# A change to a kernel

A Trainium2 kernel in raw Bass. Each change is traced through the code before it is run; then its result is given, and at the end why.

## The inputs

From the reference program:

~~~python
D_MODEL = 1024
BATCH = 1
SEQ = 256
DEPTH = 1
DEC_BATCH = 8
DEC_SEQ = 1
PAST_LEN = 2048
PAGE_SIZE = 128
C_CONF = D_MODEL
CONF_GROUPS = 16
K_CONF = 31
D_INNER = D_MODEL
SSM_HEAD_DIM = 64
N_SSM_HEADS = D_INNER // SSM_HEAD_DIM
N_SSM_GROUPS = 4
D_STATE = 128
K_SSM = 4
CHUNK = 128
CONV_DIM = D_INNER + 2 * N_SSM_GROUPS * D_STATE
D_MIX = C_CONF + D_INNER
IN_COLS = 2 * C_CONF + D_INNER + CONV_DIM + N_SSM_HEADS
N_EXPERT_GROUPS = 4
EXPERTS_PER_GROUP = 4
N_EXPERTS = N_EXPERT_GROUPS * EXPERTS_PER_GROUP
TOP_K = 2
D_FF_EXPERT = D_MODEL // 2
PLE_DIM = 256
EPS = 1e-6
kernel_name = 'hybrid_conv_ssd_hmoe_step'
~~~

The reference program's inputs, by name, type and shape:

~~~text
x_prompt: float32 [1, 256, 1024]
x_sample: float32 [8, 1, 1024]
p_prompt: float32 [1, 1, 256, 256]
p_sample: float32 [1, 8, 1, 256]
state_conf_conv: float32 [1, 8, 30, 1024]
state_ssm_conv: float32 [1, 8, 3, 2048]
state_ssm: float32 [1, 8, 16, 64, 128]
g_mix: float32 [1, 1024]
w_in: float32 [1, 1024, 5136]
conf_dw_w: float32 [1, 31, 1024]
conf_dw_b: float32 [1, 1024]
conf_ln_g: float32 [1, 1024]
conf_ln_b: float32 [1, 1024]
ssm_conv_w: float32 [1, 4, 2048]
ssm_conv_b: float32 [1, 2048]
dt_bias: float32 [1, 16]
a_log: float32 [1, 16]
d_skip: float32 [1, 16]
ssm_norm_g: float32 [1, 1024]
w_out: float32 [1, 2048, 1024]
g_ffn: float32 [1, 1024]
w_rg: float32 [1, 1024, 4]
b_rg: float32 [1, 4]
w_re: float32 [1, 1024, 16]
b_re: float32 [1, 16]
w_gate_e: float32 [1, 16, 1024, 512]
w_up_e: float32 [1, 16, 1024, 512]
w_down_e: float32 [1, 16, 512, 1024]
g_ple: float32 [1, 1024]
w_ple_gate: float32 [1, 1024, 1024]
w_ple: float32 [1, 256, 1024]
g_final: float32 [1024]
~~~

## The kernel

This version passes the check below. Parts that the changes do not touch are left out, as marked.

~~~python
from contextlib import ExitStack
import math
import numpy as np
import concourse.bass as bass
from concourse import mybir
ALU = mybir.AluOpType
ACT = mybir.ActivationFunctionType
AX = mybir.AxisListType
F32 = mybir.dt.float32
I32 = mybir.dt.int32
P = 128
D = 1024
KD = D // P
NPR = 256
NSM = 8
T = NPR + NSM
KC = 31
KS = 4
NH = 16
HD = 64
NG = 4
NX = 16
Q = 128
NE = 16
CAP = 64
MAXQ = -(-T // CAP)
PAIRS = NE // 2
FF = 512
EPS = 1e-6
SLOT = 2048
MIXR = 3
STATES = 4
MOER = 12
AHEAD = 6
NWIN = 20
NWOUT = 8
PLE_FIRST = 5
MOE_SLOT = [8, 4, 5, 6, 7, 9, 10, 11, 3, 0, 1, 2]
W_IN_ORDER = [(c[0], int(c[1])) for c in "g0 x0 x1 g1 x2 x3 g2 g3 x4 x5 g4 g5 x6 x7 g6 g7 z0 z1 z2 z3".split()]
PE_CONV = [4, 5, 6, 7]
SEQ = [(kind, i, q) for kind, i in W_IN_ORDER[:16] for q in range(2)]
SEQ += [("c", 4, 0), ("c", 5, 0), ("z", 0, 0), ("z", 0, 1), ("c", 6, 0), ("z", 1, 0), ("c", 7, 0), ("z", 1, 1)]
SEQ += [("z", i, q) for i in (2, 3) for q in range(2)]
POS = {item: n for n, item in enumerate(SEQ)}
NFIRST = 32
NSEQ = len(SEQ)
BANK = [n % 4 if n < NFIRST - 4 else n % 2 for n in range(NSEQ)]
BEFORE = [max((m for m in range(n) if BANK[m] == BANK[n]), default=-1) for n in range(NSEQ)]
SLOT_DONE = [POS[kind, i, 1] + 1 for kind, i in W_IN_ORDER]
AFTER_ITEM = [range(34, 36), range(36, 38)] + [range(36 + i, 37 + i) for i in range(2, 8)]
Z_SILU = POS["z", 3, 0]
NORM_BANK = [None, 4, 0, 4, 5]
TOK = [(0, 128), (128, 128), (256, 8)]
PRM = {}
# ... lines 55 to 59 left out
NPRM = _at
def build(nc, xT, pT, w_in, w_dt, w_out, w_moe, w_router, b_router, w_pleg, w_ple, params, hparams,
          conf_s, ssm_s, state_s, yT, conf_p_out, ssm_p_out, h_p_out, conf_s_out, ssm_s_out, h_s_out):
    with ExitStack() as ctx:
        def sb(name, shape, dt=F32):
            return ctx.enter_context(nc.sbuf_tensor(name, shape, dt))
        def sem(name):
            return ctx.enter_context(nc.semaphore(name))
# ... lines 68 to 85 left out
        cbm = sb("cbm", [P, 2, NG, P])
        mexp = sb("mexp", [P, 2, 4, P])
        ea = sb("ea", [P, 4, P])
        prod = sb("prod", [P, 256])
        asg = sb("asg", [P, 2, 2, T])
        cdec = sb("cdec", [P, 4])
        hp = sb("hp", [NH, 2])
        hs_all = sb("hs", [P, 6, T])
        hs = hs_all[0:NH, :, :]
        htok = sb("htok", [P, 6, NH])
        chd = sb("chd", [P, KD, 16])
        dtx = sb("dtx", [P, KD, NSM])
        wdt = sb("wdt", [P, KD, NH])
        scratch = ring[:, 4:MOER, :].rearrange("p a b -> p (a b)")
        state = scratch[:, 0:4096].rearrange("p (j b n) -> p j b n", j=STATES, b=NSM)
        x4 = scratch[:, 4096:6200].rearrange("p (q i t) -> p q i t", q=2, i=4)
        outer = [scratch[:, at:at + 1024].rearrange("p (b n) -> p b n", b=NSM) for at in (8192, 9216, 6200)]
        glu_s = scratch[:, 10240:12224].rearrange("p (j k b) -> p j k b", j=KD, k=KC)
        pr_s = xraw_s[:, :, :, :].rearrange("p a b c -> p (a b c)")
        taps = ring[:, 3, :].rearrange("p (q i r m) -> p q i r m", q=2, i=4, r=8)
        tap_w = ea[:, 0, :].rearrange("p (q i r) -> p q i r", q=4, i=4)
        rest = cat[:, 13:16, :].rearrange("p a b -> p (a b)")
        last_p = rest[:, 0:NX * (KS - 1)].rearrange("p (m k) -> p m k", m=NX)
        last_s = rest[:, 48:48 + NX * (KS - 1) * NSM].rearrange("p (m k b) -> p m k b", m=NX, k=KS - 1)
        last_g = rest[:, 432:432 + KD * (KC - 1)].rearrange("p (j k) -> p j k", j=KD)
        zs = scratch[:, 12224:12224 + KD * T].rearrange("p (j n) -> p j n", j=KD)
        acs = asg[:, :, :, :].rearrange("p a b n -> p (a b n)")[:, 0:8 * Q].rearrange("p (q r n) -> p q r n", q=2, r=4)
        bc_keep = prod[0:64, 0:P]
        bc_cols = prod[:, P:P + 64]
        bbc = glu[:, :, :].rearrange("p a b -> p (a b)")[:, 0:2048].rearrange("p (q b n) -> p q b n", q=2, b=NSM)
        cbc = scratch[:, 14336:16384].rearrange("p (q b n) -> p q b n", q=2, b=NSM)
        x0 = xraw[:, :, :].rearrange("p a b -> p (a b)")
        xdt = x0[:, 0:2 * D].rearrange("p (c n) -> p c n", c=2)
        xdec = x0[:, 2 * D:4 * D].rearrange("p (c n) -> p c n", c=2)
        a0 = xbc[:, :, :].rearrange("p a b -> p (a b)")
        utok = a0[:, 0:3 * D].rearrange("p (t n) -> p t n", t=3)
        sel = a0[:, 3072:3456].rearrange("p (t n) -> p t n", t=3)
        selw = a0[:, 3456:3840].rearrange("p (t n) -> p t n", t=3)
        xgt = a0[:, 0:D]
        xg = x0[:, 0:1024].rearrange("p (c n) -> p c n", c=KD)
        ysb = x0[:, 1024:2048].rearrange("p (c n) -> p c n", c=KD)
        row1 = x0[:, 1024:2048].rearrange("p (b n) -> p b n", b=2)
        silu_e = x0[:, 2048:2560]
        hid = x0[:, 2560:3072]
        hidt = x0[:, 3072:3584].rearrange("p (k n) -> p k n", k=4)
        c0 = glu[:, :, :].rearrange("p a b -> p (a b)")
        selt = c0[:, 0:T]
        seltmp = c0[:, 384:768].rearrange("p (t n) -> p t n", t=3)
        iota_s = c0[:, 768:896]
        before = c0[:, 896:1024]
        ones = c0[:, 1024:1152]
        r0 = mexp[:, :, :, :].rearrange("p a b c -> p (a b c)")
        def small(at, *shape):
            names = ["t", "s", "e"][:len(shape)]
            n = math.prod(shape)
            return r0[:, at:at + n].rearrange(f"p ({' '.join(names)}) -> p {' '.join(names)}",
                                              **dict(zip(names[1:], shape[1:])))
# ... lines 143 to 168 left out
        glu_rows = nc.dram_tensor("glu_rows", [4, P, KC - 1 + NPR], F32, kind="Internal").ap()
        acs_rows = nc.dram_tensor("acs_rows", [NH, NPR], F32, kind="Internal").ap()
        bc_rows = nc.dram_tensor("bc_rows", [8, NSM, P], F32, kind="Internal").ap()
        u_rows = nc.dram_tensor("u_rows", [T, D], F32, kind="Internal").ap()
# ... lines 173 to 179 left out
        ps = ctx.enter_context(nc.psum_tensor("ps", [P, 8, 512], F32))
        XT = [5, 6, 2, 3]
        BC = [7, 4]
        SC = [3, 4, 7, 0]
        SC_LAST = [5, 6, 7, 2]
        flat = lambda x: x.rearrange("p a b -> p (a b)")
        tile = lambda x: x.rearrange("p (k n) -> p k n", k=4)
        ahead = [tile(flat(cat[:, 0:8, :])[:, 0:SLOT]), tile(flat(u[:, :, :])[:, 0:SLOT]), tile(a0[:, D:D + SLOT]), None]
        ahead_parts = [w_k.rearrange("p (k n) -> p k n", k=2) for w_k in w_ple_k]
        kp = lambda x: x.rearrange("p (k n) -> p k n", n=512)
        hs_part = kp(flat(hs_all[:, :, :])[:, 0:1536])
        ea_part = kp(flat(ea[:, :, :]))
        asg_part = kp(asg[:, :, :, :].rearrange("p a b n -> p (a b n)")[:, 0:1024])
        btok_part = kp(btok[:, :, :, :].rearrange("p c g n -> p (c g n)"))
        def par(name, i=0, n=None):
            a, w = PRM[name]
            return prm[:, a + i:a + i + (1 if n is None else n)]
        in_x = [sem(f"in_x{i}") for i in range(2)]
        in_small, in_conv, in_wr, in_p = [sem("in_" + n) for n in
            ("params", "conv_states", "router", "ple")]
        in_st = [sem(f"in_state{i}") for i in range(STATES)]
# ... lines 201 to 223 left out
        hrow_ready = sem("hrow_ready")
        htok_psum = sem("htok_psum")
        htok_ready = sem("htok_ready")
        xtok_psum = sem("xtok_psum")
        xtok_ready = sem("xtok_ready")
        btok_psum = sem("btok_psum")
        btok_ready = sem("btok_ready")
        last_ready = sem("last_ready")
        cb_psum = sem("cb_psum")
        cb_ready = sem("cb_ready")
        bc_psum = sem("bc_psum")
        dif_ready = sem("dif_ready")
        exp_ready = sem("exp_ready")
        ea_ready = sem("ea_ready")
        m_ready = sem("m_ready")
        ce_ready = sem("ce_ready")
        y_psum = sem("y_psum")
        st_ready = sem("st_ready")
        y_ready = sem("y_ready")
        dtx_ready = sem("dtx_ready")
        rows_kept = sem("rows_kept")
        rows_stored = sem("rows_stored")
        acs_loaded = [sem(f"acs_loaded{q}") for q in range(2)]
        b_loaded = [sem(f"b_loaded{q}") for q in range(2)]
        c_loaded = [sem(f"c_loaded{q}") for q in range(2)]
        outer_ready = sem("outer_ready")
        snew_ready = sem("snew_ready")
        y_s_ready = sem("y_s_ready")
        ycat_ready = sem("ycat_ready")
        gsq_ready = sem("gsq_ready")
        gstat = sem("gstat")
        m_out_ready = sem("m_out_ready")
        out_used = sem("out_used")
        o_psum = sem("o_psum")
        o_added = sem("o_added")
        out_conf, out_ssm_p, out_ssm_s, out_h_p, out_h_s, out_y = [sem("out_" + n) for n in
            ("conf", "ssm_p", "ssm_s", "h_p", "h_s", "y")]
        wr_ready = sem("wr_ready")
        log_psum = sem("log_psum")
        logf_ready = sem("logf_ready")
        logt_psum = sem("logt_psum")
        utok_psum = sem("utok_psum")
        utok_ready = sem("utok_ready")
        r_dve = sem("r_dve")
# ... lines 268 to 304 left out
        PLE_LOADED = [16 * (len(range(i, NWIN + NWOUT, MIXR)) + 1) for i in range(MIXR)] + [16 * 17]
# ... lines 306 to 314 left out
        def _(sp):
            def read(n):
                if n < NWIN:
                    sp.wait_ge(proj_ready, SLOT_DONE[n])
                elif n < NWIN + NWOUT // 2:
                    sp.wait_ge(out_used, n - NWIN + 1)
                else:
                    sp.wait_ge(o_psum, 2 * (n - NWIN - NWOUT // 2) + 2)
            for i in range(2):
                sp.dma_start(h[:, 4 * i:4 * i + 4, :], xT[:, 4 * i:4 * i + 4, :]).then_inc(in_x[i], 16)
            def spread_taps():
                for g in range(4):
                    n = min(8, KC - 8 * g)
                    for i in range(4):
                        w = params[32 * i:32 * i + 32, PRM["conv_w"][0]:PRM["conv_w"][0] + KD * KC]
                        w = w.rearrange("p (j k) -> p j k", j=KD)[:, PE_CONV[0]:, 8 * g:8 * g + n]
                        sp.dma_start(tap_w[32 * g:32 * g + 32, :, i, 0:n], w).then_inc(taps_loaded, 16)
            def store_glu(j):
                sp.wait_ge(glu_ready, j + 1)
                sp.dma_start(glu_rows[PE_CONV.index(j)], glu[:, j, :]).then_inc(glu_stored[PE_CONV.index(j)], 16)
            def spread_glu(j):
                q = PE_CONV.index(j)
                sp.wait_ge(glu_stored[q], 16)
                if q >= 2:
                    sp.wait_ge(proj_ready, POS["c", PE_CONV[q - 2], 0] + 1)
                else:
                    sp.wait_ge(consts, 1)
                for g in range(4):
                    n = min(NPR + 7, KC - 1 + NPR - 8 * g)
                    sp.dma_start(x4[32 * g:32 * g + 32, q % 2, :, 0:n],
                                 glu_rows[q, :, 8 * g:8 * g + n].rearrange("(i p) t -> p i t", i=4))\
                        .then_inc(x4_loaded[q % 2], 16)
# ... lines 347 to 380 left out
            def load_ahead(j):
                sp.dma_start(ahead[j], w_moe[1, j].rearrange("p (k n) -> p k n", k=4)).then_inc(ahead_loaded, 16)
            def load_part(part, j, k0, k1):
                w = w_moe[1, j][:, 512 * k0:512 * k1].rearrange("p (k n) -> p k n", n=512)
                sp.dma_start(part, w).then_inc(ahead_loaded, 16)
# ... lines 386 to 404 left out
            def load_step(pair, tiles, used):
                for j in tiles:
                    sp.wait_ge(moe_used[j], used)
                    sp.dma_start(ring[:, MOE_SLOT[j], :], w_moe[pair, j]).then_inc(moe_loaded[j], 16)
# ... lines 409 to 431 left out
        def _(pool):
# ... lines 433 to 457 left out
            def new_states(i):
                pool.wait_ge(outer_ready, i + 1)
                at = state[:, i % STATES]
                g.tensor_tensor(at, at, outer[i % 3], ALU.add).then_inc(snew_ready, 1)
                pool.wait_ge(snew_ready, i + 1)
                if 2 <= i < STATES + 2:
                    pool.wait_ge(out_h_s, 16 * i)
                    pool.wait_ge(y_s_ready, i - 1)
                    pool.dma_start(state[:, i - 2], state_s[:, STATES + i - 2]).then_inc(in_st[i - 2], 16)
                pool.dma_start(h_s_out[:, i], at).then_inc(out_h_s, 16)
            def make_taps(q):
                pool.wait_ge(taps_loaded, 16 * 16)
                if q >= 2:
                    pool.wait_ge(proj_ready, POS["c", PE_CONV[q - 2], 0] + 1)
                w = tap_w[:, q].rearrange("p i r -> p (i r)")
                g.tensor_tensor(taps[:, q % 2].rearrange("p i r m -> p (i r) m"),
                                w.unsqueeze(2).to_broadcast([P, 32, 32]), fold[:, :].unsqueeze(1).to_broadcast([P, 32, 32]),
                                ALU.mult).then_inc(taps_ready, 1)
            pool.wait_ge(in_conv, 32)
            for j in range(KD):
                if j == 2:
                    pool.wait_ge(hrow_ready, 1)
                    pool.dma_start(acs_rows[:, :], hs[:, 3, 0:NPR]).then_inc(rows_stored, 16)
                pool.wait_ge(proj_evac, POS["g", j, 1] + 1)
                g.tensor_tensor(glu[:, j, KC - 1:], asg[:, 0, j % 2, 0:NPR], asg[:, 1, j % 2, 0:NPR], ALU.mult)
# ... lines 483 to 494 left out
            def spread_b(gr):
                pool.dma_start(bbc[:, gr % 2], bc_rows[gr].unsqueeze(0).to_broadcast([P, NSM, P])).then_inc(b_loaded[gr % 2], 16)
            def spread_c(gr):
                pool.dma_start(cbc[:, gr % 2], bc_rows[NG + gr].unsqueeze(0).to_broadcast([P, NSM, P]))\
                    .then_inc(c_loaded[gr % 2], 16)
# ... lines 500 to 525 left out
            pool.wait_ge(in_wr, 16)
            g.tensor_tensor(wr[:, :, 0:20], wr[:, :, 0:20], par("g_ffn", 0, KD).unsqueeze(2).to_broadcast([P, KD, 20]),
                            ALU.mult)\
                .then_inc(wr_ready, 1)
            pool.dma_start(br, b_router.rearrange("e o -> o e").to_broadcast([P, 20])).then_inc(in_wr, 16)
            pool.wait_ge(out_h_p, 16)
            pool.dma_start(pt, pT).then_inc(in_p, 16)
# ... lines 533 to 546 left out
            def gather_rows():
                g.indirect_dma_start(out=xgt, out_offset=None, in_=u_rows[:, :],
                                     in_offset=bass.IndirectOffsetOnAxis(ap=slot_tok[:, 0:1], axis=0))\
                    .then_inc(xgt_loaded, 16)
# ... lines 551 to 559 left out
        def _(act):
            a = nc.scalar
            n_self = [0]
            def link(ins):
                n_self[0] += 1
                ins.then_inc(act_self, 1)
                act.wait_ge(act_self, n_self[0])
            act.dma_start(prm[:, :], params).then_inc(in_small, 16)
            act.dma_start(wdt[:, :, :], w_dt).then_inc(in_small, 16)
            act.dma_start(hp[:, :], hparams).then_inc(in_small, 16)
            n_warm = [0]
            def load_table(func):
                if func == ACT.Ln:
                    a.preload_act_table_set("natural_log_exp_and_others")
                    return
                a.activation(warm[:, n_warm[0]:n_warm[0] + 1], eps[:, 0:1], func)
                n_warm[0] += 1
            def square(i, c, out):
                a.activation(out[:, c, :], h[:, c, :], ACT.Square).then_inc(sq_ready, 1)
            def root(i, out=None):
                act.wait_ge(stat_ready, i)
                o = ps[:, NORM_BANK[i], 0:T]
                link(a.activation(o, o, ACT.Ln, bias=eps[:, 0:1]))
                a.activation(o if out is None else out, o, ACT.Exp, scale=-0.5).then_inc(rs_ready, 1)
            act.wait_ge(consts, 1)
            load_table(ACT.Ln)
            for c in range(KD):
                act.wait_ge(in_x[c // 4], 16)
                square(1, c, cat)
            root(1)
            act.wait_ge(dt_ready, 1)
            act.wait_ge(in_small, 48)
            a.activation(hs[:, 0, :], ps[0:NH, 7, 0:T], ACT.Identity, bias=hp[:, 0:1]).then_inc(dt_act, 1)
            act.wait_ge(dt_act, 1)
            a.activation(hs[:, 1, :], hs[:, 0, :], ACT.Abs).then_inc(dt_act, 1)
            act.wait_ge(dt_act, 2)
            a.activation(hs[:, 1, :], hs[:, 1, :], ACT.Exp, scale=-1.0).then_inc(dt_act, 1)
            a.activation(hp[:, 1:2], hp[:, 1:2], ACT.Exp).then_inc(dt_act, 1)
            def evacuate(n):
                kind, i, q = SEQ[n]
                bank = BANK[n]
                if kind == "g" and i >= 2:
                    act.wait_ge(glu_ready, i - 1)
                act.wait_ge(proj_ready, n + 1)
                if kind == "g":
                    ins = a.activation(asg[:, q, i % 2, :], ps[:, bank, 0:T], ACT.Sigmoid if q else ACT.Copy)
                elif kind == "x":
                    a.activation(xraw[:, 2 * i + q, KS - 1:], ps[:, bank, 0:NPR], ACT.Copy)
                    ins = a.activation(xraw_s[:, 2 * i + q, KS - 1, :], ps[:, bank, NPR:T], ACT.Copy)
                elif kind == "c":
                    ins = a.activation(cat[:, i, 0:NPR], ps[:, bank, 0:NPR], ACT.Identity, bias=par("conv_b", i))
                else:
                    ins = a.activation(zs[:, 2 * i + q, :], ps[:, bank, 0:T], ACT.Copy if n < Z_SILU else ACT.Silu)
                ins.then_inc(proj_evac, 1)
            act.wait_ge(pool_self, 1)
            for s in range(16):
                evacuate(2 * s)
                evacuate(2 * s + 1)
                if W_IN_ORDER[s] == ("x", 7):
                    act.wait_ge(proj_evac, POS["x", 7, 1] + 1)
                    act.wait_ge(in_conv, 32)
                    a.activation(last_p, xraw[:, :, NPR:], ACT.Copy)
                    a.activation(last_s, xraw_s[:, :, 1:, :], ACT.Copy).then_inc(last_ready, 1)
                if s == 5:
                    act.wait_ge(hrow_ready, 1)
                    for c in range(2):
                        a.activation(hs[:, 4, c * Q:(c + 1) * Q], hs[:, 3, c * Q:(c + 1) * Q], ACT.Exp, scale=-1.0,
                                     bias=hs[:, 3, (c + 1) * Q - 1:(c + 1) * Q])
                    a.activation(hs[:, 4, NPR:T], hs[:, 5, NPR:T], ACT.Exp).then_inc(dt_act, 1)
            def exp_of(i):
                act.wait_ge(dif_ready, i + 1)
                a.activation(mexp[:, i % 2, :, :], mexp[:, i % 2, :, :], ACT.Exp).then_inc(exp_ready, 1)
            def exp_carry(i):
                if i > NG:
                    act.wait_ge(y_psum, i)
                a.activation(ea[:, :, :], acs[:, i % 2], ACT.Exp).then_inc(ea_ready, 1)
            def spread(i):
                c, gr = divmod(i, NG)
                if i >= 2:
                    act.wait_ge(dif_ready, i - 1)
                    if i - 2 >= NG:
                        act.wait_ge(ea_ready, i - 2 - NG + 1)
                act.dma_start(acs[:, i % 2], acs_rows[4 * gr:4 * gr + 4, c * Q:(c + 1) * Q].unsqueeze(0).to_broadcast([P, 4, Q]))\
                    .then_inc(acs_loaded[i % 2], 16)
            def decode(i):
                if i == 0:
                    act.wait_ge(dtx_ready, 1)
                act.wait_ge(in_st[i % STATES], 16 * (i // STATES + 1))
                for b in range(NSM):
                    at = state[:, i % STATES, b, :]
                    a.activation(at, at, ACT.Copy, scale=chd[:, i, 8 + b:9 + b])
                act.wait_ge(b_loaded[i // 2 % 2], 16 * (i // 4 + 1))
                if i == 2:
                    act.wait_ge(conv_s_done, 1)
                if i >= 3:
                    act.wait_ge(snew_ready, i - 2)
                for b in range(NSM):
                    ins = a.activation(outer[i % 3][:, b, :], bbc[:, i // 2 % 2, b, :], ACT.Copy, scale=dtx[:, i, b:b + 1])
                ins.then_inc(outer_ready, 1)
            for m in range(0, NX, 2):
                act.wait_ge(xconv_done, m // 2 + 1)
                a.activation(xbc[:, m:m + 2, 0:NPR], xbc[:, m:m + 2, 0:NPR], ACT.Silu).then_inc(xbc_ready, 1)
            act.wait_ge(xconv_done, NX // 2 + 1)
            act.wait_ge(conv_done, KD - len(PE_CONV))
            a.activation(xbc[:, 0:KD, NPR:T], xbc[:, 0:KD, NPR:T], ACT.Silu)
            a.activation(bc_cols.rearrange("p (m b) -> p m b", m=8), xbc[:, KD:NX, NPR:T], ACT.Silu).then_inc(xbc_ready, 1)
            act.wait_ge(rows_stored, 16)
            act.wait_ge(glu_ready, KD)
            a.activation(last_g, glu[:, :, NPR:], ACT.Copy).then_inc(last_ready, 1)
            spread(0)
            spread(1)
            evacuate(NFIRST)
            act.wait_ge(bc_psum, 1)
            a.activation(bc_keep, ps[0:64, 4, 0:P], ACT.Copy).then_inc(rows_kept, 1)
            for c in range(2):
                act.wait_ge(btok_psum, c + 1)
                a.activation(btok[:, c, :, :], ps[:, BC[c], :].rearrange("p (g n) -> p g n", g=NG), ACT.Copy)\
                    .then_inc(btok_ready, 1)
            exp_of(0)
            spread(2)
            evacuate(NFIRST + 1)
            for i in range(2 * NG):
                if i + 1 < 2 * NG:
                    exp_of(i + 1)
                    if i + 1 >= NG:
                        exp_carry(i + 1)
                    if i + 3 < 2 * NG:
                        spread(i + 3)
                if i == 6:
                    act.wait_ge(proj_evac, Z_SILU)
                    z0 = zs[:, 0:6, :]
                    a.activation(z0, z0, ACT.Silu)
                decode(i)
                for n in AFTER_ITEM[i]:
                    evacuate(n)
            load_table(ACT.Ln)
            for gr in range(NG):
                act.wait_ge(ycat_ready, gr + 1)
                a.activation(u[:, 2 * gr:2 * gr + 2, :], cat[:, 8 + 2 * gr:10 + 2 * gr, :], ACT.Square)\
                    .then_inc(gsq_ready, 1)
            for gr in range(NG):
                act.wait_ge(gstat, gr + 1)
                o = ps[:, 3 + gr, 0:T]
                ins = a.activation(o, o, ACT.Ln, bias=eps[:, 0:1])
            link(ins)
            for gr in range(NG):
                o = ps[:, 3 + gr, 0:T]
                a.activation(o, o, ACT.Exp, scale=-0.5).then_inc(g_root, 1)
            act.wait_ge(ln_xc, 1)
            act.wait_ge(out_conf, 32)
            a.activation(glu[:, :, 0:T], cat[:, 0:8, :], ACT.Square).then_inc(ln_sq, 1)
            act.wait_ge(ln_stat, 2)
            link(a.activation(ps[:, 7, 0:T], ps[:, 7, 0:T], ACT.Ln, bias=eps[:, 0:1]))
            a.activation(ps[:, 7, 0:T], ps[:, 7, 0:T], ACT.Exp, scale=-0.5).then_inc(g_root, 1)
            load_table(ACT.Silu)
            for j in range(KD):
# ... lines 716 to 727 left out
            def keep_rows(t):
                tn = TOK[t][1]
                act.wait_ge(utok_psum, t + 1)
                a.activation(utok[0:tn, t, :].rearrange("p (b n) -> p b n", b=2), ps[0:tn, 2 + 2 * t:4 + 2 * t, :],
                             ACT.Copy, scale=rs_tok[0:tn, t:t + 1]).then_inc(utok_ready, 1)
            keep_rows(0)
            keep_rows(1)
            act.wait_ge(r_dve, 1)
            a.activation(gexp, d1[:, :, 0, :], ACT.Exp).then_inc(r_act, 1)
            keep_rows(2)
            for j in range(KD):
                if j == 2:
                    act.wait_ge(r_dve, 2)
                    a.activation(e2, t1, ACT.Exp).then_inc(r_act, 1)
                if j == PLE_FIRST:
                    act.wait_ge(row_psum, 1)
# ... lines 744 to 787 left out
        def _(pe):
            mm = nc.tensor.matmul
            tr = nc.tensor.transpose
            def mean_of(x, bank, w, n0=0, n=KD):
                for k in range(n):
                    ins = mm(ps[:, bank, 0:T], w[:, :], x[:, n0 + k, 0:T], start=(k == 0), stop=(k == n - 1))
                return ins
            def mean_of_sum(i, x, last, between=None):
                bank = NORM_BANK[i]
                pe.wait_ge(sq_sum, i - 1)
                ins = mm(ps[:, bank, 0:T], mean_k[:, :], x[:, 0, :], start=True, stop=not last)
                if between:
                    between()
                for c in last:
                    pe.wait_ge(sq_ready, KD * (i - 1) + c + 1 - (KD if i == 4 else 0))
                    ins = mm(ps[:, bank, 0:T], mean_k[:, :], x[:, c, :], start=False, stop=(c == last[-1]))
                ins.then_inc(stat_ready, 1)
            def mean_square(i, x, c):
                pe.wait_ge(sq_ready, KD * (i - 1) + c + 1)
                ins = mm(ps[:, NORM_BANK[i], 0:T], mean_k[:, :], x[:, c, :], start=(c == 0), stop=(c == KD - 1))
                if c == KD - 1:
                    ins.then_inc(stat_ready, 1)
            pe.wait_ge(consts, 1)
            for c in range(KD):
                mean_square(1, cat, c)
            pe.wait_ge(in_small, 48)
            for k in range(KD):
                pe.wait_ge(u_ready, k + 1)
# ... lines 816 to 869 left out
            for hd in range(NH):
                j, q = hd // 2, HD * (hd % 2)
                ins = mm(ps[q:q + HD, 7, P + 16 * j:P + 16 * j + 16], ident[0:NH, hd:hd + 1].to_broadcast([NH, HD]),
                         hs[:, 2:6:2, NPR:T], start=True, stop=True)
            ins.then_inc(htok_psum, 1)
            project(NFIRST)
            pe.wait_ge(xbc_ready, NX // 2 + 1)
# ... lines 877 to 906 left out
            pe.wait_ge(conv_s_done, 1)
            pe.wait_ge(ea_ready, NG)
            pe.wait_ge(dif_ready, 2 * NG)
            mean_of(cat, 7, mean_k).then_inc(ln_stat, 1)
            pe.wait_ge(rows_kept, 1)
# ... lines 912 to 916 left out
            def w_out_half(n, hf):
                s = NWIN + 4 * hf + n // 2
                pe.wait_ge(mix_loaded[s % MIXR], 16 * (s // MIXR + 1))
                wv = ring[:, s % MIXR, :].rearrange("p (k n) -> p k n", k=KD)
                for k in range(KD):
                    if n == 0:
                        pe.wait_ge(a_out_ready if hf else m_out_ready, k + 1)
                    ins = mm(ps[:, n, 0:T], wv[:, k, (n % 2) * P:(n % 2 + 1) * P], cat[:, 8 * (1 - hf) + k, :],
                             start=(hf == 0 and k == 0), stop=(hf == 1 and k == KD - 1))
                    if k == KD - 1 and n % 2 and hf == 0:
                        ins.then_inc(out_used, 1)
                return ins
# ... lines 929 to 935 left out
            def raw_logits(half):
                pe.wait_ge(o_added, 4 * half + 4)
                for b in range(4):
                    c = 4 * half + b
                    ins = mm(ps[32 * b:32 * b + 32, 1, 0:T], wr[:, c, :], h[:, c, :], start=(half == 0), stop=(half == 1))
                return ins
            for n in range(KD):
                w_out_half(n, 1).then_inc(o_psum, 1)
                if n == 5:
                    pe.wait_ge(wr_ready, 1)
                    raw_logits(0)
            mean_of_sum(2, sq2, [KD - 1], lambda: raw_logits(1).then_inc(log_psum, 1))
            def turn_tokens(t):
                t0, tn = TOK[t]
                for j in range(KD):
                    pe.wait_ge(u_ready, KD + j + 1)
                    ins = tr(ps[0:tn, 2 + 2 * t + j // 4, (j % 4) * P:(j % 4 + 1) * P], u[:, j, t0:t0 + tn], ident[:, :])
                ins.then_inc(utok_psum, 1)
# ... lines 954 to 963 left out
            def ple_rows(j):
                if j >= 2:
                    pe.wait_ge(pw_ready, j - 1)
                for k in range(2):
                    ins = mm(ps[:, 3 + j % 2, 0:T], w_ple_k[k][:, j * P:(j + 1) * P], pt[:, k, :], start=(k == 0),
                             stop=(k == 1))
                ins.then_inc(pw_psum, 1)
# ... lines 971 to 986 left out
            def slot_tokens():
                for t, (_, tn) in enumerate(TOK):
                    ins = mm(ps[:, 5, 0:1], sel[0:tn, t, :], tokid[0:tn, t:t + 1], start=(t == 0), stop=(t == 2))
                ins.then_inc(tok_psum, 1)
            def turn_rows():
                for c in range(KD):
                    ins = tr(ps[:, 5 + c // 4, (c % 4) * P:(c % 4 + 1) * P], xgt[:, c * P:(c + 1) * P], ident[:, :])
                ins.then_inc(xg_psum, 1)
            def select_rows(b):
                for t, (_, tn) in enumerate(TOK):
                    ins = mm(ps[:, 5 + b, :], sel[0:tn, t, :], utok[0:tn, t, b * 512:(b + 1) * 512], start=(t == 0),
                             stop=(t == 2))
                ins.then_inc(row_psum, 1)
            def turn_selected(b):
                pe.wait_ge(row_ready[b], 1)
                for c in range(4):
                    ins = tr(ps[:, 5 + b, c * P:(c + 1) * P], row1[:, b, c * P:(c + 1) * P], ident[:, :])
                ins.then_inc(xg_psum if b else row_psum, 1)
# ... lines 1005 to 1019 left out
            def scatter(step, chunks, banks, added):
                for c in chunks:
                    if c == 0:
                        pe.wait_ge(selt_ready, step + 1)
                    if c % 4 == 0:
                        pe.wait_ge(ytok_ready[c // 4], step)
                    if c >= 4:
                        pe.wait_ge(sc_added, added + c - 3)
                    mm(ps[:, banks[c % 4], 0:T], ysb[:, c, :], selt, start=True, stop=True).then_inc(sc_psum, 1)
# ... lines 1029 to 1113 left out
        def _(dve):
            v = nc.vector
            n_self = [0]
            def link(ins):
                n_self[0] += 1
                ins.then_inc(dve_self, 1)
                dve.wait_ge(dve_self, n_self[0])
            def mark(ins):
                n_self[0] += 1
                ins.then_inc(dve_self, 1)
                return n_self[0]
            def normed(out, gain, i, out_sem):
                rs = ps[:, NORM_BANK[i], 0:T]
                dve.wait_ge(rs_ready, i)
                for j in range(KD):
                    v.scalar_tensor_tensor(out=out[:, j, :], in0=h[:, j, :], scalar=par(gain, j), in1=rs,
                                           op0=ALU.mult, op1=ALU.mult).then_inc(out_sem, 1)
            dve.wait_ge(in_small, 48)
            dve.wait_ge(in_x[0], 16)
            dve.wait_ge(in_x[1], 16)
            normed(u, "g_mix", 1, u_ready)
            X, E, DT, ACS, DEC, A = range(6)
# ... lines 1136 to 1158 left out
            def decode_conv_x():
                dve.wait_ge(in_conv, 32)
                pr = cbm[:, 0, 0:2, :].rearrange("p a (m k b) -> p (a m) k b", m=4, k=KS)
                xw = par("xconv_w", 0, NX * KS).rearrange("p (m k) -> p m k", m=NX)
                for m in (0, 8):
                    link(v.tensor_tensor(pr, xraw_s[:, m:m + 8], xw[:, m:m + 8].unsqueeze(3).to_broadcast([P, 8, KS, NSM]),
                                         ALU.mult))
                    link(v.tensor_reduce(xbc[:, m:m + 8, NPR:T], pr.rearrange("p m k b -> p m b k"), AX.X, ALU.add))
                v.tensor_tensor(xbc[:, :, NPR:T], xbc[:, :, NPR:T],
                                par("xconv_b", 0, NX).unsqueeze(2).to_broadcast([P, NX, NSM]), ALU.add)\
                    .then_inc(xconv_done, 1)
            cw = par("conv_w", 0, KD * KC)
            def decode_conv():
                dve.wait_ge(glu_ready, KD)
                prod_s = scratch[:, 6200:6200 + KD * KC * NSM]
                link(v.tensor_tensor(prod_s.rearrange("p (a b) -> p a b", b=NSM),
                                     glu_s.rearrange("p j k b -> p (j k) b"),
                                     cw.unsqueeze(2).to_broadcast([P, KD * KC, NSM]), ALU.mult))
                link(v.tensor_reduce(cat[:, 0:KD, NPR:T], prod_s.rearrange("p (j k b) -> p j b k", j=KD, k=KC), AX.X,
                                     ALU.add))
                v.tensor_tensor(cat[:, 0:KD, NPR:T], cat[:, 0:KD, NPR:T],
                                par("conv_b", 0, KD).unsqueeze(2).to_broadcast([P, KD, NSM]), ALU.add)\
                    .then_inc(conv_s_done, 1)
            def conv_x(m):
# ... lines 1183 to 1226 left out
            decode_conv()
            dve.wait_ge(htok_psum, 1)
            v.tensor_copy(chd[:, :, :], ps[:, 7, P:2 * P].rearrange("p (j n) -> p j n", j=KD))
            v.tensor_copy(htok[:, :, :], ps[:, 7, 0:6 * NH].rearrange("p (v n) -> p v n", v=6)).then_inc(htok_ready, 1)
# ... lines 1231 to 1233 left out
            def scale_x(i):
                c, hf = divmod(i, 2)
                dve.wait_ge(xtok_psum, i + 1)
                src = ps[:, XT[i], :].rearrange("p (h d) -> p h d", h=8)
                for dst, row in ((xdt, c), (xdec, 2 + c)):
                    ins = v.tensor_tensor(dst[:, c, hf * 512:(hf + 1) * 512].rearrange("p (h d) -> p h d", h=8), src,
                                          htok[:, row, hf * 8:hf * 8 + 8].unsqueeze(2).to_broadcast([P, 8, HD]), ALU.mult)
                ins.then_inc(xtok_ready, 1)
            scale_x(0)
            scale_x(1)
            for c in range(2):
                dve.wait_ge(cb_psum, c + 1)
                v.tensor_tensor(cbm[:, c, :, :], ps[:, 5 + c, :].rearrange("p (g n) -> p g n", g=NG),
                                causal.unsqueeze(1).to_broadcast([P, NG, P]), ALU.mult).then_inc(cb_ready, 1)
            dve.wait_ge(cb_ready, 2)
            def spread_done(i):
                c, gr = divmod(i, NG)
                dve.wait_ge(exp_ready, i + 1)
                v.tensor_tensor(mexp[:, i % 2, :, :], mexp[:, i % 2, :, :],
                                cbm[:, c, gr, :].unsqueeze(1).to_broadcast([P, 4, P]), ALU.mult).then_inc(m_ready, 1)
                if c == 1:
                    dve.wait_ge(ea_ready, gr + 1)
                    link(v.tensor_copy(cdec[:, :], ea[:, :, P - 1]))
                    v.tensor_tensor(ea[:, :, :], ea[:, :, :],
                                    xbc[:, 12 + gr, Q:2 * Q].unsqueeze(1).to_broadcast([P, 4, P]), ALU.mult)\
                        .then_inc(ce_ready, 1)
            def take(i):
                c, gr = divmod(i, NG)
                bank = 5 + i % 2
                dve.wait_ge(y_psum, i + 1)
                cols = slice(gr * 256, (gr + 1) * 256)
                if c == 0:
                    v.tensor_copy(hst[:, cols], ps[:, bank, 256:512]).then_inc(st_ready, 1)
                else:
                    hv = hst[:, cols].rearrange("p (r d) -> p r d", r=4)
                    link(v.tensor_tensor(hv, hv, cdec[:, :].unsqueeze(2).to_broadcast([P, 4, HD]), ALU.mult))
                    v.tensor_tensor(hst[:, cols], hst[:, cols], ps[:, bank, 256:512], ALU.add).then_inc(st_ready, 1)
                for jj in range(2):
                    j = 2 * gr + jj
                    ins = v.scalar_tensor_tensor(out=cat[:, 8 + j, c * Q:(c + 1) * Q], in0=xbc[:, j, c * Q:(c + 1) * Q],
                                                 scalar=par("d_skip", j), in1=ps[:, bank, jj * P:(jj + 1) * P],
                                                 op0=ALU.mult, op1=ALU.add)
                ins.then_inc(y_ready, 1)
            def difference(i):
                c, gr = divmod(i, NG)
                dve.wait_ge(acs_loaded[i % 2], 16 * (i // 2 + 1))
                if i >= 2:
                    dve.wait_ge(y_psum, i - 1)
                for r in range(4):
                    hd = 4 * gr + r
                    ins = v.tensor_scalar(mexp[:, i % 2, r, :], acs[:, i % 2, r, :],
                                          htok[:, 4 + c, hd:hd + 1], 0.0, ALU.add, ALU.min)
                ins.then_inc(dif_ready, 1)
            def decode(i):
                dve.wait_ge(snew_ready, i + 1)
                dve.wait_ge(c_loaded[i // 2 % 2], 16 * (i // 4 + 1))
                at = [0, 0]
                for b in range(NSM):
                    if b > 1:
                        dve.wait_ge(dve_self, at[b % 2])
                    at[b % 2] = mark(v.tensor_tensor_reduce(
                        out=pr_s[:, 256 + P * (b % 2):256 + P * (b % 2 + 1)], in0=state[:, i % STATES, b, :],
                        in1=cbc[:, i // 2 % 2, b, :], scale=1.0, scalar=0.0, op0=ALU.mult, op1=ALU.add,
                        accum_out=cat[:, 8 + i, NPR + b:NPR + b + 1]))
                dve.wait_ge(dve_self, at[1])
                v.scalar_tensor_tensor(out=cat[:, 8 + i, NPR:T], in0=xbc[:, i, NPR:T], scalar=par("d_skip", i),
                                       in1=cat[:, 8 + i, NPR:T], op0=ALU.mult, op1=ALU.add).then_inc(y_s_ready, 1)
            dve.wait_ge(xbc_ready, NX // 2 + 1)
            v.tensor_tensor(dtx[:, :, :], xbc[:, 0:KD, NPR:T], chd[:, :, 0:8], ALU.mult).then_inc(dtx_ready, 1)
            difference(0)
            for i in range(2 * NG):
                if i == NG:
# ... lines 1306 to 1318 left out
            def gate_y(gr):
                dve.wait_ge(y_s_ready, 2 * gr + 2)
                v.tensor_tensor(cat[:, 8 + 2 * gr:10 + 2 * gr, :], cat[:, 8 + 2 * gr:10 + 2 * gr, :],
                                zs[:, 2 * gr:2 * gr + 2, :], ALU.mult).then_inc(ycat_ready, 1)
# ... lines 1323 to 1330 left out
            v.tensor_tensor(cat[:, 0:8, :], cat[:, 0:8, :],
                            ps[:, 7, 0:T].unsqueeze(1).to_broadcast([P, KD, T]), ALU.subtract).then_inc(ln_xc, 1)
            for gr in range(NG):
                dve.wait_ge(g_root, gr + 1)
# ... lines 1335 to 1338 left out
            for j in range(0, KD, 2):
                v.tensor_tensor(cat[:, j:j + 2, :], cat[:, j:j + 2, :],
                                ps[:, 7, 0:T].unsqueeze(1).to_broadcast([P, 2, T]), ALU.mult).then_inc(ln_n, 1)
            def add_square(i, x, c):
                dve.wait_ge(sq_ready, KD * (i - 1) + c + 1 - (KD if i == 4 else 0))
                return v.tensor_tensor(x[:, 0, :], x[:, 0, :], x[:, c, :], ALU.add)
# ... lines 1345 to 1360 left out
            v.tensor_tensor(logit[:, 0:2, :], ps[:, 1, 264:304].rearrange("p (t n) -> p t n", t=2),
                            br.unsqueeze(1).to_broadcast([P, 2, 20]), ALU.add)
            link(v.tensor_tensor(logit[0:NSM, 2, :], ps[0:NSM, 1, 304:324], br[0:NSM, :], ALU.add))
            sets = logit.rearrange("p t (s e) -> p t s e", s=5)
            of_set = lambda x: x.unsqueeze(3).to_broadcast([P, 3, 5, 4])
            i4 = iota4.unsqueeze(1).unsqueeze(1).to_broadcast([P, 3, 5, 4])
            def first_of(x, top, d, c, low, onehot):
                link(v.tensor_reduce(top, x, AX.X, ALU.max))
                ins = v.tensor_tensor(d, x, of_set(top), ALU.subtract)
                if d is d1:
                    ins.then_inc(r_dve, 1)
                    dve.wait_ge(r_dve, 1)
                else:
                    link(ins)
                link(v.tensor_scalar(c, d, 0.0, -8.0, ALU.is_ge, ALU.mult))
                link(v.tensor_tensor(c, c, i4, ALU.add))
                link(v.tensor_reduce(low, c, AX.X, ALU.min))
                link(v.tensor_tensor(onehot, c, of_set(low), ALU.is_equal))
# ... lines 1379 to 1381 left out
            gsel = oh1[:, :, 0, :]
            by_group = gsel.unsqueeze(3).to_broadcast([P, 3, 4, 4])
            experts = lambda x: x.rearrange("p t (g e) -> p t g e", g=4)
            link(v.tensor_tensor(oh12, oh1[:, :, 1:5, :], oh2[:, :, 1:5, :], ALU.add))
            v.tensor_tensor(experts(a12), oh12, by_group, ALU.mult).then_inc(assigned, 1)
# ... lines 1387 to 1389 left out
            link(ins)
            link(v.tensor_tensor(p_both, a_both, iota16.unsqueeze(1).unsqueeze(1).to_broadcast([P, 2, 3, 16]), ALU.mult))
            link(v.tensor_tensor(dm, dm, gsel, ALU.mult))
            v.tensor_reduce(base, p_both, AX.X, ALU.add)
# ... lines 1394 to 1396 left out
            v.tensor_tensor(p_both[:, :, 0:2, :], a_both[:, :, 0:2, :],
                            ps[:, 1, 384:416].rearrange("p (t n) -> p t n", t=2).unsqueeze(1).to_broadcast([P, 2, 2, 16]),
                            ALU.mult)
            link(v.tensor_tensor(p_both[0:NSM, :, 2, :], a_both[0:NSM, :, 2, :],
# ... lines 1401 to 1408 left out
            def make_sel():
                for t in range(3):
                    ins = v.tensor_scalar(sel[:, t, :], iota_s, gs1[:, t, :], None, ALU.is_equal)
                return ins
            def add_sel():
                for t in range(3):
                    ins = v.scalar_tensor_tensor(out=sel[:, t, :], in0=iota_s, scalar=gs2[:, t, :], in1=sel[:, t, :],
                                                 op0=ALU.is_equal, op1=ALU.add)
                return ins
# ... lines 1418 to 1430 left out
            def keep_tokens(n):
                dve.wait_ge(tok_psum, n)
                v.tensor_copy(slot_tok[:, 0:1], ps[:, 5, 0:1]).then_inc(tok_ready, 1)
# ... lines 1434 to 1444 left out
            def add_rows(base, banks):
                for c in range(KD):
                    dve.wait_ge(sc_psum, base + c + 1)
                    v.tensor_tensor(h[:, c, :], h[:, c, :], ps[:, banks[c % 4], 0:T], ALU.add).then_inc(sc_added, 1)
# ... lines 1449 to 1483 left out
            def scale_gate(j):
                dve.wait_ge(gate_psum, j + 1)
                v.tensor_tensor(sg[:, j % 4, :], ps[:, j % 4, 0:T], rs_gate, ALU.mult)\
                    .then_inc(gate_scaled, 1)
# ... lines 1488 to 1509 left out
    def feat(a, n):
        a = f(a)
        return np.moveaxis(a.reshape(a.shape[:-1] + (n, P)), (-1, -2), (0, 1))
    def slots(w, k, n):
        w = f(w)
        return w.reshape(k, P, w.shape[1] // n, n).transpose(2, 1, 0, 3).reshape(-1, P, k * n)
# ... lines 1516 to 1546 left out
_OUTS = [("yT", (P, KD, T)), ("conf_p_out", (P, KD, KC - 1)), ("ssm_p_out", (P, NX, KS - 1)), ("h_p_out", (P, D)),
         ("conf_s_out", (P, KD, KC - 1, NSM)), ("ssm_s_out", (P, NX, KS - 1, NSM)), ("h_s_out", (P, KD, NSM, P))]
def kernel(**inputs):
# ... lines 1550 to 1553 left out
    for name, a in _layout(inputs).items():
        arrays[f"in_{name}"] = a
        args[name] = nc.dram_tensor(f"in_{name}", a.shape, F32, kind="ExternalInput").ap()
    for name, shape in _OUTS:
        args[name] = nc.dram_tensor(f"out_{name}", shape, F32, kind="ExternalOutput").ap()
# ... lines 1559 to 1573 left out
~~~

## The check

Each version is built for the chip and then run in the instruction-level simulator with its race detector on. The run must end, and the outputs must be finite and agree with the reference within bounds. A version can fail by a data race, a semaphore race, a deadlock, NaN or inf, wrong values, a read of memory that it has not written, or a refusal by the build. The simulator fills memory that was never written with NaN and refuses most reads of bytes that still belong to an earlier tile. The race detector takes semaphore waits and drains, with what follows from them, as order. Queue order serves between TensorE's matmuls and transposes, except in the row-tile case below; on another engine it does not order a compute instruction's write after an earlier compute instruction's read, whatever the distance. It also counts as data races, when nothing orders them, two engines on one PSUM bank and 32-partition quadrant, reads included; two matmuls from different row tiles of one tiling mode into one bank and quadrant; and two Pool instructions in which different Q7 cores both read or both write the same 16 partitions, the cores being counted from each operand's start partition. A wait on an engine's compute instruction covers its earlier compute instructions. Most reads of SBUF or PSUM bytes last written under another tensor's name are refused, padding included.

## Change 1, to the kernel above

~~~diff
--- before.py
+++ after.py
@@ -12,6 +12,7 @@
 D = 1024
 KD = D // P
 NPR = 256
+ACS = 5
 NSM = 8
 T = NPR + NSM
 KC = 31
@@ -109,7 +110,9 @@
         last_s = rest[:, 48:48 + NX * (KS - 1) * NSM].rearrange("p (m k b) -> p m k b", m=NX, k=KS - 1)
         last_g = rest[:, 432:432 + KD * (KC - 1)].rearrange("p (j k) -> p j k", j=KD)
         zs = scratch[:, 12224:12224 + KD * T].rearrange("p (j n) -> p j n", j=KD)
-        acs = asg[:, :, :, :].rearrange("p a b n -> p (a b n)")[:, 0:8 * Q].rearrange("p (q r n) -> p q r n", q=2, r=4)
+        acs_of = lambda x, q: [x.rearrange("p a n -> p (a n)")[:, 4 * Q * i:4 * Q * i + 4 * Q].rearrange("p (r n) -> p r n", r=4)
+                               for i in range(q)]
+        acs = acs_of(asg[:, :, :, :].rearrange("p a b n -> p (a b) n"), 2) + acs_of(hs_all[:, :, :], 3)
         bc_keep = prod[0:64, 0:P]
         bc_cols = prod[:, P:P + 64]
         bbc = glu[:, :, :].rearrange("p a b -> p (a b)")[:, 0:2048].rearrange("p (q b n) -> p q b n", q=2, b=NSM)
@@ -243,7 +246,8 @@
         dtx_ready = sem("dtx_ready")
         rows_kept = sem("rows_kept")
         rows_stored = sem("rows_stored")
-        acs_loaded = [sem(f"acs_loaded{q}") for q in range(2)]
+        acs_loaded = [sem(f"acs_loaded{q}") for q in range(2)] + in_x + [in_small]
+        ACS_BASE = [0, 0, 16, 16, 48]
         b_loaded = [sem(f"b_loaded{q}") for q in range(2)]
         c_loaded = [sem(f"c_loaded{q}") for q in range(2)]
         outer_ready = sem("outer_ready")
@@ -632,15 +636,15 @@
             def exp_carry(i):
                 if i > NG:
                     act.wait_ge(y_psum, i)
-                a.activation(ea[:, :, :], acs[:, i % 2], ACT.Exp).then_inc(ea_ready, 1)
+                a.activation(ea[:, :, :], acs[i % ACS], ACT.Exp).then_inc(ea_ready, 1)
             def spread(i):
                 c, gr = divmod(i, NG)
-                if i >= 2:
-                    act.wait_ge(dif_ready, i - 1)
-                    if i - 2 >= NG:
-                        act.wait_ge(ea_ready, i - 2 - NG + 1)
-                act.dma_start(acs[:, i % 2], acs_rows[4 * gr:4 * gr + 4, c * Q:(c + 1) * Q].unsqueeze(0).to_broadcast([P, 4, Q]))\
-                    .then_inc(acs_loaded[i % 2], 16)
+                if i >= ACS:
+                    act.wait_ge(dif_ready, i - ACS + 1)
+                    if i - ACS >= NG:
+                        act.wait_ge(ea_ready, i - ACS - NG + 1)
+                act.dma_start(acs[i % ACS], acs_rows[4 * gr:4 * gr + 4, c * Q:(c + 1) * Q].unsqueeze(0).to_broadcast([P, 4, Q]))\
+                    .then_inc(acs_loaded[i % ACS], 16)
             def decode(i):
                 if i == 0:
                     act.wait_ge(dtx_ready, 1)
@@ -668,6 +672,9 @@
             a.activation(last_g, glu[:, :, NPR:], ACT.Copy).then_inc(last_ready, 1)
             spread(0)
             spread(1)
+            act.wait_ge(htok_psum, 1)
+            for i in range(2, ACS):
+                spread(i)
             evacuate(NFIRST)
             act.wait_ge(bc_psum, 1)
             a.activation(bc_keep, ps[0:64, 4, 0:P], ACT.Copy).then_inc(rows_kept, 1)
@@ -676,15 +683,14 @@
                 a.activation(btok[:, c, :, :], ps[:, BC[c], :].rearrange("p (g n) -> p g n", g=NG), ACT.Copy)\
                     .then_inc(btok_ready, 1)
             exp_of(0)
-            spread(2)
             evacuate(NFIRST + 1)
             for i in range(2 * NG):
                 if i + 1 < 2 * NG:
                     exp_of(i + 1)
                     if i + 1 >= NG:
                         exp_carry(i + 1)
-                    if i + 3 < 2 * NG:
-                        spread(i + 3)
+                    if i + ACS < 2 * NG:
+                        spread(i + ACS)
                 if i == 6:
                     act.wait_ge(proj_evac, Z_SILU)
                     z0 = zs[:, 0:6, :]
@@ -1276,12 +1282,12 @@
                 ins.then_inc(y_ready, 1)
             def difference(i):
                 c, gr = divmod(i, NG)
-                dve.wait_ge(acs_loaded[i % 2], 16 * (i // 2 + 1))
+                dve.wait_ge(acs_loaded[i % ACS], ACS_BASE[i % ACS] + 16 * (i // ACS + 1))
                 if i >= 2:
                     dve.wait_ge(y_psum, i - 1)
                 for r in range(4):
                     hd = 4 * gr + r
-                    ins = v.tensor_scalar(mexp[:, i % 2, r, :], acs[:, i % 2, r, :],
+                    ins = v.tensor_scalar(mexp[:, i % 2, r, :], acs[i % ACS][:, r, :],
                                           htok[:, 4 + c, hd:hd + 1], 0.0, ALU.add, ALU.min)
                 ins.then_inc(dif_ready, 1)
             def decode(i):
~~~

### Trace

1. Hunks in order.
- Module constant `ACS = 5` is added.
- `acs` becomes a list of five [P, 4, 128] views: two in `asg`, three in `hs_all`.
- `acs_loaded` becomes five semaphores: two of its own, `in_x[0]`, `in_x[1]`, `in_small`; `ACS_BASE = [0, 0, 16, 16, 48]`.
- `exp_carry` reads `acs[i % ACS]`; `spread` writes `acs[i % ACS]`, waits on `dif_ready` and `ea_ready` at distance ACS, increments `acs_loaded[i % ACS]`.
- ScalarE adds `act.wait_ge(htok_psum, 1)` and `spread(2..4)` before `evacuate(NFIRST)`.
- The old `spread(2)` goes; the loop calls `spread(i + ACS)`.
- VectorE `difference` waits on `acs_loaded[i % ACS]` at `ACS_BASE[i % ACS] + 16 * (i // ACS + 1)` and reads `acs[i % ACS][:, r, :]`.

2. The views. `asg` is [P, 2, 2, 264], 1056 floats per partition; slots 0 and 1 take 0:512 and 512:1024, the bytes of the old `acs[:, 0]` and `acs[:, 1]`. `hs_all` is [P, 6, 264], 1584 floats; slots 2, 3, 4 take 0:512, 512:1024, 1024:1536. All are in bounds, and each keeps its parent tensor's name. No tensor and no semaphore is added.

3. The name `ACS` in each function. In the ScalarE function no printed line assigns it, so it resolves to the module value 5; lines 716 to 727 and 744 to 787 are left out. The VectorE function is `def _(dve):`, and it holds the unchanged line `X, E, DT, ACS, DEC, A = range(6)`. That makes `ACS` a local of the function with value 3, the row of `hs` that the Pool line `pool.dma_start(acs_rows[:, :], hs[:, 3, 0:NPR])` stores. `difference` is defined inside that function, so its `ACS` is the enclosing local, 3. Do producer and consumer agree on the ring length? They do not: ScalarE cycles over 5 slots, VectorE over 3.

4. Producer by hand, ACS = 5. `spread(i)` writes slot `i % 5`:
- i = 0, 1: slots 0, 1; `acs_loaded0`, `acs_loaded1` reach 16.
- i = 2, 3: slots 2, 3; `in_x[0]`, `in_x[1]` go from 16 to 32.
- i = 4: slot 4; `in_small` goes from 48 to 64.
- i = 5 (loop trip 0): waits `dif_ready >= 1`, slot 0, `acs_loaded0` to 32.
- i = 6 (trip 1): waits `dif_ready >= 2`, slot 1, `acs_loaded1` to 32.
- i = 7 (trip 2): waits `dif_ready >= 3`, slot 2, `in_x[0]` to 48.
The `ea_ready` branch needs `i - 5 >= 4`, which never holds for i up to 7. The printed increments of `in_x` (one load each) and `in_small` (three loads) match the bases 16, 16, 48. Final values: 32, 32, 48, 32, 64.

5. Consumer by hand, ACS = 3. `difference(i)` uses slot `i % 3` and the count `ACS_BASE[i % 3] + 16 * (i // 3 + 1)`:
- i = 0: slot 0, `>= 16`, data of spread(0). Right.
- i = 1: slot 1, `>= 16`, spread(1). Right.
- i = 2: `in_x[0] >= 32`, spread(2). Right.
- i = 3: `acs_loaded0 >= 32`, data of spread(5): chunk 1, heads 4 to 7, where chunk 0, heads 12 to 15 is wanted.
- i = 4: `acs_loaded1 >= 32`, data of spread(6), wanted spread(4).
- i = 5: `in_x[0] >= 48`, data of spread(7), wanted spread(5).
- i = 6: `acs_loaded0 >= 0 + 16 * 3 = 48`.
- i = 7: `acs_loaded1 >= 48`.

6. Can trips 3 to 5 proceed? `difference(3)` needs spread(5), issued in ScalarE trip 0 after `exp_of(1)` (`dif_ready >= 2`); trips 0 and 1 supply that. `difference(4)` needs spread(6), after `exp_of(2)` (`dif_ready >= 3`). `difference(5)` needs spread(7), after `exp_of(3)` (`dif_ready >= 4`). Each is satisfied by earlier differences, so these trips run with the wrong rows. The values stay finite: `ALU.add` then `ALU.min` with 0.0 bounds the argument of Exp, and the slots are fully written by DMA. The VectorE loop body in lines 1306 to 1318 is left out, so the interleaving with `decode` is not traced.

7. Do those wrong reads race? Slot 0 is read by difference(0), written by spread(5) after `dif_ready >= 1`, read by difference(3) after the full count 32; no later spread writes it. Slots 1 and 2 follow the same pattern with `dif_ready >= 2` and `>= 3`. Each count is reached by one DMA at a time: spread(5) follows `dif_ready >= 1`, which follows the wait for 16. These accesses are ordered.

8. `exp_carry` reads slot `i % 5` with no wait on `acs_loaded`; its order comes from `exp_of(i)` waiting `dif_ready >= i + 1`, which had covered the load of the same slot. `exp_carry(4)` reads slot 4, loaded by spread(4) on `in_small`. With VectorE on a ring of 3, no printed line waits for `in_small >= 64`. The Trainium skill, DMA: Bandwidth & Descriptors, states that completion is not FIFO per issuing engine, so the wait of difference(4) on spread(6) does not cover spread(4). `exp_carry(4)` comes in ScalarE trip 3, after `dif_ready >= 5`, which step 6 shows reachable. The DMA write to `hs_all` 1024:1536 and the ScalarE read of it have no order, and this is met before difference(6).

9. Trip 6. `acs_loaded0` is incremented only by spread(0) and spread(5) and ends at 32; the wait for 48 is never met. VectorE stops, `exp_of(6)` waits on `dif_ready >= 7`, and TensorE's `pe.wait_ge(dif_ready, 2 * NG)` never passes. This hang is certain on every schedule.

10. Reuse of `hs_all`. The printed TensorE read `hs[:, 2:6:2, NPR:T]` ends with `then_inc(htok_psum, 1)`, which the new wait covers, with TensorE's earlier reads. The Pool store of `hs[:, 3]` is covered by `act.wait_ge(rows_stored, 16)`. ScalarE's own write to `hs[:, 4, NPR:T]` is read by that matmul; the wait joining them is in left-out lines, as are VectorE's accesses in 1136 to 1158 and the later load into `hs_part`. `htok_psum` is raised ahead of `project(NFIRST)`, so the new wait adds no cycle on the printed lines.

11. Shared semaphores. Other engines wait `in_x >= 16` and `in_small >= 48`. VectorE's waits precede `normed`, and TensorE's precedes the `htok_psum` matmul, which follows `u_ready`; the new increments follow `htok_psum >= 1`, so the early waits are ordered before them.

12. Weighing. The shadowed `ACS` yields three faults: wrong rows from difference(3), an unordered write and read of slot 4 at `exp_carry(4)`, and an unsatisfiable wait at difference(6). Wrong values are never compared because the run cannot end. The slot 4 pair lacks any semaphore order regardless of timing, and in ScalarE trip 3 `exp_carry(4)` comes right after the wait for `dif_ready >= 5`, so it is likely reached before the stall at trip 6. The race detector goes by waits, so the forecast is a data race on `hs_all` slot 4, with the deadlock next in line if the race is reported only at the end.

Verdict before the run: it fails with a data race (chance of passing: 2 in 100).

### Result

The version deadlocked.

~~~text
DeadlockException: Deadlock detected!
simulate(): machine quiescent with 16 timeline(s) still parked — deadlock:
  core 0 I-143: parked on SemWait { wait: SyncWait { sync_type: semaphore, id: 118, ant_name: Some("proj_ready"), wait_mode: sem_ge_imm, wait_value: Some(42), wait_reg: None }, receive_overhead_ns: 0 }
  core 0 I-1880: parked on SemWait { wait: SyncWait { sync_type: semaphore, id: 149, ant_name: Some("m_ready"), wait_mode: sem_ge_imm, wait_value: Some(6), wait_reg: None }, receive_overhead_ns: 12 }
  core 0 I-3407: parked on SemWait { wait: SyncWait { sync_type: semaphore, id: 157, ant_name: Some("acs_loaded0"), wait_mode: sem_ge_imm, wait_value: Some(48), wait_reg: None }, receive_overhead_ns: 11 }
  core 0 I-571: parked on SemWait { wait: SyncWait { sync_type: semaphore, id: 163, ant_name: Some("outer_ready"), wait_mode: sem_ge_imm, wait_value: Some(6), wait_reg: None }, receive_overhead_ns: 35 }
  core 0 I-939: parked on SemWait { wait: SyncWait { sync_type: semaphore, id: 146, ant_name: Some("dif_ready"), wait_mode: sem_ge_imm, wait_value: Some(7), wait_reg: None }, receive_overhead_ns: 8 }
[cut]
~~~

## Trying a fix

Steps 3, 5 and 9 found this. VectorE is parked on `acs_loaded0` at 48, `difference(6)` on a ring of 3, while spread(0) and spread(5) give 32; `dif_ready` at 7 and `m_ready` at 6 follow. `difference` needs the five-slot length, without touching the row name `ACS`.

~~~diff
--- before.py
+++ after.py
@@ -1283,10 +1283,10 @@
             def difference(i):
                 c, gr = divmod(i, NG)
-                dve.wait_ge(acs_loaded[i % ACS], ACS_BASE[i % ACS] + 16 * (i // ACS + 1))
+                dve.wait_ge(acs_loaded[i % len(acs)], ACS_BASE[i % len(acs)] + 16 * (i // len(acs) + 1))
                 if i >= 2:
                     dve.wait_ge(y_psum, i - 1)
                 for r in range(4):
                     hd = 4 * gr + r
-                    ins = v.tensor_scalar(mexp[:, i % 2, r, :], acs[i % ACS][:, r, :],
+                    ins = v.tensor_scalar(mexp[:, i % 2, r, :], acs[i % len(acs)][:, r, :],
                                           htok[:, 4 + c, hd:hd + 1], 0.0, ALU.add, ALU.min)
                 ins.then_inc(dif_ready, 1)
~~~

`len(acs)` is 5, so the eight waits become 16, 16, 32, 32, 64, 32, 32, 48, each met by the matching spread. `difference(4)` now waits for `in_small`, which also orders `exp_carry(4)` through `dif_ready`. No space or count changes. The remaining risk is the load into `hs_part`: its guard is left out and may precede the last reads of slots 2 to 4. That race could have been hidden, but a pass is more likely. Chance of passing: 82 in 100.

The patched version passed the check.

The pass confirms that a five-slot `difference` ends the hang and gives right values; the patched version was not run on a chip. It cures the fault and keeps all five slots and the early spreads, giving up nothing. The feared race with the load into `hs_part` did not show; its guard is in left-out lines. The local `ACS` still shadows the constant, so a later use of the ring length in that function could slip again.

## Why change 1 failed

Python binds a free name in a nested function to the nearest enclosing function that assigns it, before the module is searched, so one name can mean two numbers in two engine functions. Before the change, `difference` indexed with the literal `i % 2`, and the local row number could not reach it.

A chip would hang as well (not run): the Trainium skill, Debugging Trainium Hangs, lists unsatisfiable semaphore waits as a cause of hangs.

The trace in hindsight. Steps 3 to 5 and 9 hold. Step 12 ranked wrongly: "The race detector goes by waits, so the forecast is a data race on `hs_all` slot 4". It assumed that the unordered pair of step 8 would stop the run before the stall. The printed message names no race, although ScalarE had likely passed `exp_carry(4)`; why none appears is not shown.

Step 8 is right that no printed line waits for `in_small` at 64, but its conclusion that the wait on `spread(6)` cannot cover `spread(4)` goes beyond the page it cites. The Trainium skill, DMA: Bandwidth & Descriptors, states that each DMA engine consumes a queue's descriptors in ring order and that its semaphore increment lands only after that engine's earlier writes; its warning about completion order concerns a later DMA on fewer engines. Both loads are issued from ScalarE with the same 128-partition shape, so on a chip the full count of `spread(6)` likely implies that `spread(4)` has landed. Whether the race detector counts that as order is not shown.

Step 9 had already called the hang "certain on every schedule", and that arithmetic should have ranked first. Its `pe.wait_ge(dif_ready, 2 * NG)` indeed never passes, but TensorE likely parks earlier, on `m_ready`.

To carry over. When a change adds a module constant used inside several engine functions, search each enclosing function for a local of the same name, then compare every wait value with the final count of its semaphore. An executed wait above that count, on a semaphore that is never cleared or lowered, hangs on every schedule and outranks a suspected missing order that has not been shown to be a race.
